# A change to a kernel

A Trainium2 kernel in raw Bass. Each change is traced through the code before it is run; then its result is given, and at the end why.

## The inputs

From the reference program:

~~~python
D_MODEL = 1024
BATCH = 1
SEQ = 256
DEPTH = 2
HEAD_DIM = 64
HG_HEADS = 4
HG_WIDTH = HG_HEADS * HEAD_DIM
HG_CHUNK = 64
ATT_HEADS = 8
ATT_KV_HEADS = 2
ATT_WIDTH = ATT_HEADS * HEAD_DIM
ATT_KV_WIDTH = ATT_KV_HEADS * HEAD_DIM
WINDOW = 128
ROPE_THETA = 10000.0
SG_GROUPS = 4
SG_WIDTH = SG_GROUPS * HEAD_DIM
SG_CHUNK = 128
MIX_WIDTH = HG_WIDTH + ATT_WIDTH + SG_WIDTH
IN_SPLITS = (HG_WIDTH, HG_WIDTH, HG_WIDTH, HG_WIDTH,
             ATT_WIDTH, ATT_KV_WIDTH, ATT_KV_WIDTH,
             SG_WIDTH, SG_WIDTH)
IN_WIDTH = sum(IN_SPLITS)
D_FF = 2816
PLE_DIM = 256
N_NORMS = 8
EPS = 1e-6
MASK_VALUE = -1e30
LB_FLOOR = 1e-30
N_META = 16
N_A_LAYERS = DEPTH // 2
N_B_LAYERS = DEPTH - N_A_LAYERS
CONV_W = 3
N_HEADS = 8
QK_NOPE_DIM = 128
QK_ROPE_DIM = 64
V_DIM = 128
Q_RANK = 384
KV_RANK = 256
Q_BLOCK = 128
N_GROUPS = 8
EXPERTS_PER_GROUP = 8
N_EXPERTS = N_GROUPS * EXPERTS_PER_GROUP
TOP_K_IN_GROUP = 2
D_EXPERT = 256
EXPERT_BLOCK = 128
NORM_EPS = 1e-6
def setup_inputs(seed=0):
    out = dict(first_inputs(seed))
    for name, value in second_inputs(seed + 1).items():
        if name != "x":
            out[name + "_2"] = value
    return out
def setup_inputs(seed=0):
    import zlib
    import numpy as np
    out = dict(_drawn_inputs(seed))
    spreads = {}
    factors = {'attn_sinks': 4.041,
     'norm_mix_g_2': 3.59,
     'norm_ffn_g_2': 3.805,
     'kv_norm_g_2': 8.0,
     'ckv_norm_g_2': 8.0,
     'cq_norm_g_2': 8.0,
     'final_norm_g_2': 2.827}
    for name, (base, spread) in spreads.items():
        noise = np.random.default_rng([zlib.crc32(name.encode()), seed]).standard_normal(out[name].shape)
        drawn = base * np.exp(spread * noise) if base else spread * noise
        out[name] = __import__('jax').numpy.asarray(drawn.astype(out[name].dtype))
    for name, factor in factors.items():
        out[name] = (out[name] * factor).astype(out[name].dtype)
    return out
~~~

## The kernel

This version passes the check below. Parts that the changes do not touch are left out, as marked.

~~~python
from contextlib import ExitStack
import numpy as np
import concourse.bass as bass
from concourse import mybir
F32 = mybir.dt.float32
I32 = mybir.dt.int32
ALU = mybir.AluOpType
ACT = mybir.ActivationFunctionType
AX = mybir.AxisListType
P = 128
D = 1024
KD = D // P
# ... lines 13 to 118 left out
class Semaphores:
    def __init__(self, sem):
# ... lines 121 to 136 left out
        self.h_upd = sem("h_upd")
# ... lines 138 to 193 left out
        self.const2_loaded = sem("const2_loaded")
# ... lines 195 to 210 left out
class MoeSemaphores:
    def __init__(self, sem):
# ... lines 213 to 219 left out
        self.xgT_ready = sem("xgT_ready")
# ... lines 221 to 229 left out
        self.added = sem("added")
def build(nc, A, out):
    ctx = ExitStack()
    with ctx:
        def sb(name, shape, dt=F32):
            return ctx.enter_context(nc.sbuf_tensor(name, shape, dt))
        S = Semaphores(lambda name: ctx.enter_context(nc.semaphore(name)))
# ... lines 237 to 249 left out
        PS = ctx.enter_context(nc.psum_tensor("PS", [P, 8, 512], F32))
        rowsf = rows[:, :, :].rearrange("p a b -> p (a b)")
        const2 = rowsf[:, 0:NCONST2]
        xT2 = rowsf[:, 1024:1024 + KD * T2].rearrange("p (k t) -> p k t", k=KD)
        def cst(name):
            o, n = CONST_AT[name]
            return const2[:, o:o + n] if name in SECOND else const[:, o:o + n]
        ident = cst("ident")
        row_at, n_rows2 = row_starts({k: A[k].shape for k in ROWS2})
# ... lines 259 to 328 left out
        def first_tables(pool):
            g_, settle = nc.gpsimd, pool.drain
            pool.wait_ge(S.small_loaded, SMALL_LOADS)
            pool.wait_ge(S.const2_loaded, 16)
# ... lines 333 to 345 left out
            for k, dst, quarter in ((k1, rope_sin, 0.0), (k2, rope_cos, np.pi / 2)):
# ... lines 347 to 354 left out
                if k is k1:
# ... lines 356 to 378 left out
        def tile2(v):
            return v.rearrange("p (a b) -> p a b", a=2)
# ... lines 381 to 383 left out
        x_in = A["x"].rearrange("o (t p) d -> p (o t) d", p=P)
# ... lines 385 to 396 left out
        M = [MoeSemaphores(lambda name: ctx.enter_context(nc.semaphore(f"moe{i}_{name}"))) for i in range(DEPTH)]
# ... lines 398 to 465 left out
        def mla_weights(sp, groups):
# ... lines 467 to 472 left out
            load(0, ring[:, 0, 0:3072], A["mla_dkv"], 2)
            load(1, ring[:, 1, 0:3072], A["mla_dq"], 2)
            load(2, ring[:, 2, 0:4096], A["mla_ukv"], 2)
            sp.wait_ge(M[0].dn_used, groups * 2 * GROUP)
            load(3, ring[:, 3, 0:4608], A["mla_uq"], 3)
            sp.wait_ge(S.mla_down_done, 6)
            wo = A["w_o_2"][0].rearrange("(k p) f -> p k f", p=P)
# ... lines 480 to 497 left out
        def mla_pe(pe):
# ... lines 499 to 507 left out
            def down(w, src, m, bank):
                for k in range(KD):
                    last = mm(PS[:, bank, 0:T2], lhsT=w[:, k, m * P:(m + 1) * P], rhs=src[:, k, :], start=k == 0, stop=k == KD - 1)
# ... lines 511 to 570 left out
            def scores(s):
# ... lines 572 to 581 left out
                if p is None:
# ... lines 583 to 595 left out
            def probs_turn(s):
                (t, p), b = STEPS[s], bank_set(s)
                pe.wait_ge(S.xn_ready, PROBS0 + s + 1)
                if p is None:
# ... lines 600 to 608 left out
            def outputs(s):
                (t, p), b = STEPS[s], bank_set(s)
                pe.wait_ge(S.mla_probsT, s + 1)
                if p is None:
# ... lines 613 to 677 left out
        KV_ITEMS = NH2 + 6
# ... lines 679 to 681 left out
        def mla_act(act):
            a_ = nc.scalar
            act.dma_start(rope_rows_, A["mla_rope"].rearrange("p (a b) -> p a b", a=2)).then_inc(S.const2_loaded, 16)
# ... lines 685 to 690 left out
            for m in range(5):
                bank = m if m < 2 else 2 + m
                act.wait_ge(S.mla_down_done, m + 1 if m < 2 else m + 2)
                a_.activation(latsq[:, m, :], PS[:, bank, 0:T2], ACT.Square).then_inc(S.mla_lat_copied, 1)
                if m == 1:
                    router_loads(act, 1)
            item = 0
            def copy(dst, w, cols_):
                nonlocal item
                bank = item % 4 if item < KV_ITEMS else 4 + (item - KV_ITEMS) % 2
                act.wait_ge(S.mla_products, item + 1)
                a_.activation(dst, PS[0:w, bank, 0:cols_], ACT.Copy).then_inc(S.mla_copied, 1)
# ... lines 703 to 712 left out
            def exps(s):
                (t, p), b = STEPS[s], 2 * (s % 4)
                act.wait_ge(S.mla_masked, s + 1)
                if p is None:
# ... lines 717 to 723 left out
            def probs_copied(s):
                (t, p), b = STEPS[s], bank_set(s)
                act.wait_ge(S.mla_probs_turned, s + 1)
                if p is None:
# ... lines 728 to 732 left out
            def outputs_copied(s):
                (t, p), b = STEPS[s], bank_set(s)
                act.wait_ge(S.mla_pv, s + 1)
                if p is None:
# ... lines 737 to 758 left out
            act.dma_start(rows[:, 3, :], A["final_norm_g_2"].unsqueeze(0).to_broadcast([P, D])).then_inc(S.final_loaded, 16)
        def mla_vec(dve):
# ... lines 761 to 785 left out
            dve.wait_ge(S.const2_loaded, 48)
            dve.wait_ge(S.mla_down_done, 3)
            def turned_by(tmp, bank):
                v_.tensor_tensor(tmp[:, 0, :], PS[:, bank, 0:T2], rope_rows_[:, 0, :], ALU.mult)
                for j in range(4):
                    a, b = 32 * j, 32 * (j ^ 1)
                    v_.tensor_tensor(tmp[a:a + 32, 1, :], PS[b:b + 32, bank, 0:T2], rope_rows_[a:a + 32, 1, :], ALU.mult)
# ... lines 793 to 818 left out
            def masked(s):
                (t, p), b, c = STEPS[s], bank_set(s), 2 * (s % 4)
                dve.wait_ge(S.mla_scores, s + 1)
                if p is None:
# ... lines 823 to 841 left out
            def scaled(s):
                (t, p), c = STEPS[s], 2 * (s % 4)
                dve.wait_ge(S.mla_probs, s + 1)
                if p is None:
# ... lines 846 to 875 left out
        def second_weights(sp, load):
            bcu = A["conv_w_in_2"][0].rearrange("(k p) f -> p k f", p=P)
# ... lines 878 to 880 left out
            w = A["conv_w_out_2"][0].rearrange("(k p) f -> p k f", p=P)
            sp.wait_ge(S.h_upd, 9)
# ... lines 883 to 890 left out
        def experts(sp, i):
            def part(e, j, n):
                src = A["expert_parts"][i][e]
# ... lines 894 to 927 left out
        def h2_copied(b, turned_at, t, n, bank, gain):
            act = nc.scalar
            act.wait_ge(S.h2_turned, H2_TURNED[b] + turned_at)
            for k in range(4):
                last = act.activation(xT[:, 4 * n + k, xcol(t)], PS[:, bank, k * P:(k + 1) * P], ACT.Copy,
                                      scale=gain[:, 4 * n + k:4 * n + k + 1])
            last.then_inc(S.h2T_act, 1)
        def h2_square(b, half_at, t, n):
            act = nc.scalar
            if half_at is not None:
# ... lines 938 to 940 left out
        def meta_copied(dve, b, turned_at, bank, outs):
            dve.wait_ge(S.h2_turned, H2_TURNED[b] + turned_at)
            for dst, gain in outs:
                last = nc.vector.tensor_tensor(dst[:, :, 0:META], PS[:, bank, 0:KD * META].rearrange("p (k w) -> p k w", w=META),
# ... lines 945 to 954 left out
        def h2_turn(b, t, n, bank, half_at):
# ... lines 956 to 958 left out
            if t == 2:
                for k in range(KD):
                    last = pe.transpose(PS[:, bank, k * META:(k + 1) * META], h[0:META, 2, k * P:(k + 1) * P], ident[0:META, 0:META])
            else:
                for k in range(4):
                    last = pe.transpose(PS[:, bank, k * P:(k + 1) * P], h[:, t, (4 * n + k) * P:(4 * n + k + 1) * P], ident)
            last.then_inc(S.h2_turned, 1)
        def meta_strips(src, w):
            for n in range(2):
                for c in range(2):
                    for j in range(4):
                        last = nc.tensor.matmul(PS[32 * j:32 * j + 32, 4 + n, :], lhsT=src[:, 2 * j + c, 0:32], rhs=w(n, 2 * j + c),
                                                start=c == 0, stop=c == 1)
                        if n == c == 1:
                            last.then_inc(S.strips_done, 1)
        def meta_fold(i, bank):
            pe = nc.tensor
            pe.wait_ge(S.const2_loaded, 32)
            pe.wait_ge(S.strips_copied, i + 1)
            for n in range(2):
                last = pe.matmul(PS[0:META, bank + n, :], lhsT=cst("fold"), rhs=strips[:, n, :], start=True, stop=True)
            last.then_inc(S.out_done, 1)
        def conv_projection(pe):
            mm = nc.tensor.matmul
            def products(t, n, ks):
                for k in ks:
                    last = mm(PS[:, 2 * t + n, :], lhsT=convT[:, k, xcol(t)], rhs=conv_out(n, k), start=k == 0, stop=k == KD - 1)
                return last
            for n in range(2):
                products(0, n, range(KD - 1))
            pe.wait_ge(S.conv_ready, KD)
            for n in range(2):
                products(0, n, [KD - 1]).then_inc(S.out_done, 1)
            meta_strips(convT, conv_out)
            products(1, 0, range(KD)).then_inc(S.out_done, 1)
            meta_fold(0, 6)
            for n in range(2):
                h2_turn(1, 0, n, n, n + 1)
            products(1, 1, range(4))
            h2_turn(1, 2, 0, 6, 4)
            h2_turn(1, 1, 0, 2, 3)
            products(1, 1, range(4, KD)).then_inc(S.out_done, 1)
        def router_products(pe, i):
            b = 2 * i + 1
            def logits(t, ks=range(KD)):
                r = META if t == 2 else P
                for k in ks:
                    last = nc.tensor.matmul(PS[0:r, 4, t * (NG + NE):(t + 1) * (NG + NE)], lhsT=xT[:, k, xcol(t)], rhs=wr[:, k, :],
                                            start=k == 0, stop=k == KD - 1)
                return last
            pe.wait_ge(M[i].router_loaded, 48)
            pe.wait_ge(S.h2T_act, H2T_ACT[b] + 2)
            logits(0)
            pe.wait_ge(S.h2T_vec, H2T_VEC[b] + 1)
            logits(2)
            pe.wait_ge(S.h2T_act, H2T_ACT[b] + 3)
            h2_turn(b, 1, 1, 3, 5)
            logits(1, range(4))
            pe.wait_ge(S.h2T_vec, H2T_VEC[b] + 2)
            logits(1, range(4, KD)).then_inc(M[i].pe_step, 1)
        def out_act(act, i, gain):
            b = 2 * i + 1
            act.wait_ge(S.strips_done, 4 * i + 4)
            nc.scalar.activation(strips, PS[:, 4:6, :], ACT.Copy).then_inc(S.strips_copied, 1)
            for n in range(2):
                h2_square(b, n + 1, 0, n)
            for n in range(2):
                h2_copied(b, n + 1, 0, n, 2 * i + n, gain)
            h2_square(b, 3, 1, 0)
            h2_square(b, 4, 2, 0)
            h2_copied(b, 4, 1, 0, 2 - 2 * i, gain)
            h2_square(b, 5, 1, 1).then_inc(S.h2_sq, 1)
        OUT_BANK = [{(0, 0): 0, (0, 1): 1, (1, 0): 2, (1, 1): 3}, {(0, 0): 6, (0, 1): 7, (1, 0): 6, (1, 1): 7}]
        FOLD_BANK = [6, 0]
        def out_added(dve, i, count, t, n):
            dve.wait_ge(S.out_done, 5 * i + count)
            c = slice(512 * n, 512 * n + 512)
            nc.vector.tensor_tensor(h[:, t, c], h[:, t, c], PS[:, OUT_BANK[i][t, n], :], ALU.add).then_inc(S.h2_half, 1)
        def out_vec(dve, i, gain):
            if i == 0:
                out_added(dve, i, 1, 0, 0)
                out_added(dve, i, 2, 0, 1)
            out_added(dve, i, 3, 1, 0)
            dve.wait_ge(S.out_done, 5 * i + 4)
            f = FOLD_BANK[i]
            nc.vector.tensor_tensor(tile2(h[0:META, 2, :]), tile2(h[0:META, 2, :]), PS[0:META, f:f + 2, :], ALU.add).then_inc(S.h2_half, 1)
            meta_copied(dve, 2 * i + 1, 3, 6, [(xT, gain)])
            out_added(dve, i, 5, 1, 1)
# ... lines 1047 to 1055 stand in the diff
            for t in range(2):
                act.wait_ge(S.h_half, 16 * DEPTH + 2 * t + 2)
# ... lines 1058 to 1063 stand in the diff
            for t in range(2):
                act.wait_ge(S.h2_half, H2_HALF[4] + t + 1)
                a_.activation(xn[:, t, :], h[:, t, :], ACT.Square, scale=1.0 / 32, accum_out=ssq[:, 0, t:t + 1]).then_inc(S.h2_sq, 1)
        def router_loads(act, i):
            with nc.allow_non_contiguous_dma(reason="short rows"):
                act.dma_start(wr[:, :, 0:NG], A["w_grp_2"][i].rearrange("(k p) f -> p k f", p=P)).then_inc(M[i].router_loaded, 16)
                act.dma_start(gk, A["norm_ffn_g_2"][i].rearrange("(p k) -> p k", k=KD)).then_inc(M[i].router_loaded, 16)
            act.dma_start(wr[:, :, NG:], A["w_exp_2"][i].rearrange("(k p) f -> p k f", p=P)).then_inc(M[i].router_loaded, 16)
        def moe_act(act, i, r):
            a_ = nc.scalar
            out_act(act, i, cols("norm_ffn_g_2", 8, 8 * i))
            act.wait_ge(S.rstd_ready, r + 1)
            act.drain()
            for t in range(3):
                w = META if t == 2 else P
                last = a_.activation(xn[0:w, t, :].rearrange("p (k c) -> p k c", k=KD),
                                     h[0:w, t, :].rearrange("p (c k) -> p k c", k=KD), ACT.Copy, scale=rs[0:w, t:t + 1])
            last.then_inc(S.xn2_ready, 1)
            act.wait_ge(M[i].vec_step, 1)
            a_.activation(r8[2], r8[1], ACT.Exp).then_inc(M[i].act_step, 1)
            act.wait_ge(M[i].vec_step, 2)
            a_.activation(r1[4], r1[3], ACT.Exp).then_inc(M[i].act_step, 1)
            act.wait_ge(M[i].routed, 1)
            groups = act.value_load(ng[0:1, 0:1], min_val=NE // GROUP, max_val=MAX_GROUPS)
            act.sem_inc(M[i].y_copied, 2)
            act.preload_act_table_set("silu_and_others")
            with act.Fori(0, groups) as g:
                act.wait_ge(gu_used[i][1], g * GROUP + GROUP)
                act.wait_ge(M[i].hidden, g + 1)
                a_.activation(sl, PS[:, 2, 0:DE], ACT.Silu).then_inc(M[i].silu, 1)
                act.wait_ge(M[i].hid_turned, g + 1)
                a_.activation(weightsT, PS[:, 4, 0:T2], ACT.Copy)
                a_.activation(hidT, PS[:, 3, 0:2 * P].rearrange("p (f c) -> p f c", f=2), ACT.Copy).then_inc(M[i].hidT_ready, 1)
                for n in range(2):
                    act.wait_ge(M[i].dn_used, g * 2 * GROUP + GROUP * (n + 1))
                    a_.activation(ysb[:, 512 * n:512 * n + 512], PS[:, 4 + n, :], ACT.Copy).then_inc(M[i].y_copied, 1)
        def second_vec(dve, rstd):
            v_, settle = nc.vector, dve.drain
            v_.memset(zp[:, :, 0:2], 0.0)
            gain = cols("norm_mix_g_2", 8)
            meta_copied(dve, 0, 3, 4, [(xT, gain)])
            last_quarter(dve, 0, 5, gain)
            h2_rstd(dve, 0, 28)
            for t in range(3):
                w = META if t == 2 else P
                last = v_.tensor_scalar(diag3[0:w, t, 0:w], ident[0:w, 0:w], rs[0:w, t:t + 1], None, ALU.mult)
            last.then_inc(S.diag_ready, 1)
            dve.wait_ge(S.r_done, 3 * DEPTH + 1)
            v_.tensor_copy(rb3, PS[:, 7, 0:T2])
            settle()
            v_.tensor_tensor(rb3sq, rb3, rb3, ALU.mult)
            settle()
            for x in range(KD):
                b = x % 2
                dve.wait_ge(S.conv_products, x + 1)
                v_.tensor_tensor(cb[:, b, 1, :], PS[:, 3 * b + 1, 0:T2], rb3sq, ALU.mult)
                v_.tensor_tensor(cb[:, b, 0, :], PS[:, 3 * b, 0:T2], rb3, ALU.mult)
                settle()
                v_.tensor_tensor(zp[:, b, 2:], cb[:, b, 1, :], PS[:, 3 * b + 2, 0:T2], ALU.mult)
                settle()
                w = [cols("conv_w_2", 1, 8 * k + x) for k in range(3)]
                v_.tensor_scalar(cy[:, b, :], zp[:, b, 0:T2], w[0], None, ALU.mult)
                settle()
                for k in (1, 2):
                    v_.scalar_tensor_tensor(cy[:, b, :], zp[:, b, k:k + T2], w[k], cy[:, b, :], ALU.mult, ALU.add)
                    settle()
                v_.tensor_tensor(convT[:, x, :], cy[:, b, :], cb[:, b, 0, :], ALU.mult).then_inc(S.conv_ready, 1)
            moe_vec(dve, 0, 29)
            mla_vec(dve)
            moe_vec(dve, 1, 33)
            for t in range(2):
                dve.wait_ge(S.h2_sq, 5 + t)
                v_.tensor_scalar(ms[:, t:t + 1], ssq[:, 0, t:t + 1], EPS, None, ALU.add).then_inc(S.ms_ready, 1)
            dve.wait_ge(S.final_loaded, 128)
            for t in range(2):
                dve.wait_ge(S.rstd_ready, 35 + t)
                v_.scalar_tensor_tensor(xn[:, t, :], h[:, t, :], rs[:, t:t + 1], rows[:, 3, :], ALU.mult, ALU.mult).then_inc(S.out_ready, 1)
        def moe_vec(dve, i, r):
            v_, settle = nc.vector, dve.drain
            dve.wait_ge(S.const2_loaded, 32)
# ... lines 1144 to 1171 left out
                w = META if t == 2 else P
                v_.tensor_scalar(lg2[0:w, t, :], PS[0:w, 4, t * (NG + NE):(t + 1) * (NG + NE)], rs[0:w, t:t + 1], None, ALU.mult)
            settle()
            gl8 = lg2[:, :, 0:NG]
            v_.tensor_reduce(r1[0], gl8, AX.X, ALU.max)
            settle()
            v_.tensor_tensor(r8[1], gl8, b8(r1[0]), ALU.subtract).then_inc(M[i].vec_step, 1)
            first_of(r8[3], gl8, r1[0], r8[0], r1[1])
            settle()
            tmp = e1.rearrange("p t (e g) -> p t e g", e=8)
            v_.tensor_tensor(tmp, lg2[:, :, NG:].rearrange("p t (g e) -> p t e g", g=NG),
                             r8[3].unsqueeze(2).to_broadcast([P, 3, 8, 8]), ALU.mult)
            settle()
            v_.tensor_reduce(r8[4], tmp, AX.X, ALU.add)
            settle()
            v_.tensor_reduce(r1[1], r8[4], AX.X, ALU.max)
            settle()
            first_of(r8[5], r8[4], r1[1], r8[0], r1[2])
            settle()
            v_.scalar_tensor_tensor(r8[6], r8[5], -1e30, r8[4], ALU.mult, ALU.add)
            settle()
            v_.tensor_reduce(r1[2], r8[6], AX.X, ALU.max)
            settle()
            v_.tensor_tensor(r1[3], r1[2], r1[1], ALU.subtract).then_inc(M[i].vec_step, 1)
            first_of(r8[7], r8[6], r1[2], r8[0], r1[5])
            v_.tensor_tensor(r8[8], r8[3], b8(cst("valid")), ALU.mult)
            settle()
            for dst, one in ((e1, r8[5]), (e2, r8[7])):
                v_.tensor_tensor(dst.rearrange("p t (g e) -> p t g e", g=NG), r8[8].unsqueeze(3).to_broadcast([P, 3, 8, 8]),
                                 one.unsqueeze(2).to_broadcast([P, 3, 8, 8]), ALU.mult)
            settle()
            v_.tensor_tensor(msel, e1, e2, ALU.add)
            settle()
            v_.tensor_tensor(sums[:, 3, :], msel[:, 0, :], msel[:, 1, :], ALU.add)
            settle()
            v_.tensor_tensor(sums[:, 4, :], sums[:, 3, :], msel[:, 2, :], ALU.add).then_inc(M[i].vec_step, 1)
            v_.tensor_tensor(tab, e12, first_slot.unsqueeze(1).unsqueeze(1).to_broadcast([P, 2, 3, NE]), ALU.mult)
            settle()
            v_.tensor_reduce(slot6, tab, AX.X, ALU.add)
            settle()
            rank = PS[:, 6, 0:192].rearrange("p (t e) -> p t e", t=3).unsqueeze(1).to_broadcast([P, 2, 3, NE])
            dve.wait_ge(M[i].pe_step, 2)
            v_.tensor_tensor(tab, e12, rank, ALU.mult)
            settle()
            v_.tensor_reduce(rank6, tab, AX.X, ALU.add)
            settle()
            v_.tensor_scalar(over6, rank6, float(BLK), float(BLK * MAX_BLOCKS), ALU.is_ge, ALU.mult)
            v_.tensor_tensor(pos.rearrange("p (a t) -> p a t", a=2), rank6, slot6, ALU.add)
            settle()
            v_.tensor_tensor(pos.rearrange("p (a t) -> p a t", a=2), pos.rearrange("p (a t) -> p a t", a=2), over6, ALU.add)
            settle()
            first_selection()
            cnt = PS[:, 6, 192:256]
            v_.tensor_tensor(thr, cnt.unsqueeze(2).to_broadcast([P, NE, 8]),
                             cst("block_starts").unsqueeze(1).to_broadcast([P, NE, 8]), ALU.is_gt)
            settle()
            v_.tensor_reduce(nextra, thr, AX.X, ALU.add)
            settle()
            v_.tensor_tensor_scan(xend, cst("ones")[:, 0:NE], nextra, 0.0, ALU.mult, ALU.add)
            settle()
            v_.tensor_tensor(dg, xend, ident[:, 0:NE], ALU.mult)
            v_.tensor_scalar(cmpk, iota[:, 0:8], float(GROUP), xend[:, NE - 1:NE], ALU.mult, ALU.is_lt)
            settle()
            v_.tensor_reduce(endcol, dg, AX.X, ALU.add)
            v_.tensor_reduce(ngf, cmpk, AX.X, ALU.add)
            settle()
            v_.tensor_scalar(cmpe[0:NE, :], iota[0:NE, 0:32], endcol[0:NE, :], None, ALU.is_ge).then_inc(M[i].vec_step, 1)
            v_.tensor_scalar(ngf, ngf, float(NE // GROUP), None, ALU.add)
            v_.tensor_copy(eid[:, 0:NE], iota[:, 0:NE])
            settle()
            v_.tensor_copy(ng, ngf)
            v_.tensor_scalar(ng_last, ngf, -1.0, None, ALU.add)
            v_.tensor_tensor(xstart, xend, nextra, ALU.subtract)
            def selection():
                v_.tensor_scalar(pos, pos, -float(P), None, ALU.add)
                settle()
                first_selection()
            def weights():
                for t in range(3):
                    v_.tensor_scalar(weights_[:, t, :], iota, pos[:, t:t + 1], wgt[0][:, t:t + 1], ALU.is_equal, ALU.mult)
# ... lines 1252 to 1262 stand in the diff
                    dve.wait_ge(M[i].selected, 2 * n + half + 1)
                    v_.tensor_tensor(xgT[:, ks], PS[:, half, :].rearrange("p (k w) -> p k w", w=P),
                                     gk[:, ks].unsqueeze(2).to_broadcast([P, HALF, P]), ALU.mult).then_inc(M[i].xgT_ready, 1)
            gathered(0, 0)
            dve.wait_ge(M[i].pe_step, 3)
            v_.tensor_scalar(eid[:, NE:NE + 32], PS[:, 7, 0:32], float(NE - 1), None, ALU.min).then_inc(M[i].routed, 1)
            dve.wait_ge(M[i].act_step, 2)
            v_.tensor_reduce(r1[6], r8[2], AX.X, ALU.add)
            v_.tensor_scalar(r1[7], r1[4], 1.0, None, ALU.add)
            settle()
            v_.tensor_tensor(r1[6], r1[6], r1[7], ALU.mult)
            settle()
            v_.reciprocal(wgt[0], r1[6])
            settle()
            v_.tensor_tensor(wgt[1], wgt[0], r1[4], ALU.mult)
            gathered(0, 1)
            v_.memset(ysb, 0.0)
            v_.memset(weightsT, 0.0)
            settle()
            dve.sem_inc(M[i].hidden, 1)
            dve.sem_inc(M[i].added, 1)
            v_.scalar_tensor_tensor(extra_slot, xstart, float(BLK), first_slot, ALU.mult, ALU.subtract)
            settle()
            v_.tensor_scalar(extra_slot, extra_slot, float(BLK * (NE - 1)), None, ALU.add)
            settle()
            v_.tensor_tensor(tab, e12, extra_slot.unsqueeze(1).unsqueeze(1).to_broadcast([P, 2, 3, NE]), ALU.mult)
            v_.tensor_scalar(over6, rank6, float(BLK), None, ALU.is_ge)
            settle()
            v_.tensor_reduce(extra6, tab, AX.X, ALU.add)
            v_.tensor_tensor(pos.rearrange("p (a t) -> p a t", a=2), rank6, slot6, ALU.add)
            settle()
            v_.tensor_tensor(extra6, extra6, over6, ALU.mult)
            settle()
            v_.tensor_tensor(pos.rearrange("p (a t) -> p a t", a=2), pos.rearrange("p (a t) -> p a t", a=2), extra6, ALU.add)
            settle()
            dve.wait_ge(M[i].routed, 1)
            groups = dve.value_load(ng[0:1, 0:1], min_val=NE // GROUP, max_val=MAX_GROUPS)
            final = dve.value_load(ng_last[0:1, 0:1], min_val=NE // GROUP - 1, max_val=MAX_GROUPS - 1)
            dve.wait_ge(S.xn2_ready, i + 1)
            def group(g, is_last):
                dve.wait_ge(M[i].y_copied, 2 * g + 2)
# ... lines 1304 to 1315 stand in the diff
                group(g, False)
            group(final, True)
            for t, banks in ((0, 6), (1, 0), (2, 2))[0:3 - i]:
                dve.wait_ge(M[i].combined, 3 * groups + t + 1)
                if i == 0 and t < 2:
                    for n in range(2):
                        c = slice(512 * n, 512 * n + 512)
                        v_.tensor_tensor(h[:, t, c], h[:, t, c], PS[:, banks + n, :], ALU.add).then_inc(S.h2_half, 1)
                else:
                    w = META if t == 2 else P
                    v_.tensor_tensor(tile2(h[0:w, t, :]), tile2(h[0:w, t, :]), PS[0:w, banks:banks + 2, :],
                                     ALU.add).then_inc(S.h2_half, 1)
        def second_pe(pe, loaded, dense):
            mm = nc.tensor.matmul
            for u, (t, n) in enumerate(((0, 0), (0, 1), (2, 0), (1, 0), (1, 1))):
                if t < 2:
                    pe.wait_ge(S.h_half, 16 * DEPTH + 2 * t + n + 1)
                h2_turn(0, t, n, 2 * t + n, None)
            pe.wait_ge(S.h2T_act, 3)
            pe.wait_ge(S.h2T_vec, 2)
            for x in range(KD):
                slot, j, b = x // 2, x % 2, x % 2
                w = ring[:, slot, :].rearrange("p (s k f) -> p s k f", s=3, k=KD)
                if j == 0:
                    loaded(16, slot)
                if x >= 2:
                    pe.wait_ge(S.conv_ready, x - 1)
                for s in range(3):
                    for k in range(KD):
                        last = mm(PS[:, 3 * b + s, 0:T2], lhsT=w[:, s, k, j * P:(j + 1) * P], rhs=xT[:, k, :],
                                  start=k == 0, stop=k == KD - 1)
                    if x == 0 and s == 1:
                        pe.wait_ge(S.diag_ready, 3 * DEPTH + 1)
                        for t in range(3):
                            r = META if t == 2 else P
                            spread_ = mm(PS[:, 7, xcol(t)], lhsT=cst("ones")[0:r, :], rhs=diag3[0:r, t, 0:r], start=True, stop=True)
                        spread_.then_inc(S.r_done, 1)
                last.then_inc(S.conv_products, 1)
                if j == 1:
                    pe.drain().then_inc(slot_free[0][slot], 1)
            pe.wait_ge(S.final_loaded, 112)
            pe.wait_ge(S.conv_ready, KD - 1)
            conv_projection(pe)
            router_products(pe, 0)
            moe_pe(pe, 0)
            mla_pe(pe)
            router_products(pe, 1)
            moe_pe(pe, 1)
        def dense_rows(src, w, bank, t, width, kk, at=0):
            rows_ = META if t == 2 else P
            for k in range(kk):
                last = nc.tensor.matmul(PS[0:rows_, bank, at:at + width], lhsT=src[:, k, xcol(t)], rhs=w[:, k, 0:width],
                                        start=k == 0, stop=k == kk - 1)
            return last
        def moe_pe(pe, i):
            mm = nc.tensor.matmul
            def warm(n):
                for _ in range(n):
                    mm(PS[:, 5, :], lhsT=ident, rhs=const[:, WARM:WARM + 512], start=True, stop=True)
            warm(9)
            pe.wait_ge(M[i].vec_step, 3)
            mm(PS[:, 6, 192:256], lhsT=cst("ones"), rhs=sums[:, 4, :], start=True, stop=True)
            mm(PS[:, 6, 0:64], lhsT=cst("before"), rhs=msel[:, 0, :], start=True, stop=True)
            mm(PS[:, 6, 64:192], lhsT=cst("before"), rhs=sums[:, 1:3, :], start=True, stop=False)
            last = mm(PS[:, 6, 64:192], lhsT=cst("ones"), rhs=sums[:, 0:4:3, :], start=False, stop=True)
            last.then_inc(M[i].pe_step, 1)
            warm(4)
            def select(n, half):
                if half == 0:
                    pe.wait_ge(M[i].onehot_ready, n)
                for k in range(HALF * half, HALF * half + HALF):
                    for t in range(3):
                        w = META if t == 2 else P
                        last = mm(PS[:, half, (k % HALF) * P:(k % HALF + 1) * P], lhsT=xn[0:w, t, k * P:(k + 1) * P],
                                  rhs=onehot[0:w, t, :], start=t == 0, stop=t == 2)
                last.then_inc(M[i].selected, 1)
            pe.wait_ge(S.xn2_ready, i + 1)
            select(1, 0)
            pe.wait_ge(M[i].vec_step, 4)
            mm(PS[:, 7, 0:32], lhsT=cst("ones")[0:NE, :], rhs=cmpe[0:NE, :], start=True, stop=True).then_inc(M[i].pe_step, 1)
            select(1, 1)
# ... lines 1397 to 1406 stand in the diff
                    last = mm(PS[0:w, bank + c, :], lhsT=weightsT[:, P * t:P * t + w], rhs=ysb[:, c * 512:(c + 1) * 512],
                              start=True, stop=True)
                last.then_inc(M[i].combined, 1)
            gu = [ring[:, j, 0:2 * PART].rearrange("p (k w) -> p k w", k=KD) for j in range(GROUP)]
            def hidden_turn(g):
                pe.wait_ge(M[i].hidden, g + 2)
                for f in range(2):
                    last = nc.tensor.transpose(PS[:, 3, f * P:(f + 1) * P], hid2[:, f * P:(f + 1) * P], ident)
                pe.wait_ge(M[i].weights_ready, g + 1)
                for t in range(3):
                    w = META if t == 2 else P
                    last = nc.tensor.transpose(PS[:, 4, P * t:P * t + w], weights_[0:w, t, :], ident[0:w, 0:w])
                last.then_inc(M[i].hid_turned, 1)
            def group(g, is_last):
                for half in range(2):
                    pe.wait_ge(M[i].xgT_ready, 2 * g + half + 1)
                    pe.wait_ge(gu_loaded[i][half], g * 64 + 64)
                    for k in range(HALF * half, HALF * half + HALF):
                        for j in range(GROUP):
                            last = mm(PS[BLK * j:BLK * (j + 1), 2, :], lhsT=xgT[:, k, j * BLK:(j + 1) * BLK],
                                      rhs=gu[j][:, k, :], start=k == 0, stop=k == KD - 1)
# ... lines 1428 to 1435 stand in the diff
                    combine(g, 1)
                    select(g + 2, 1)
                    combine(g, 2)
                hidden_turn(g)
                pe.wait_ge(M[i].hidT_ready, g + 1)
                pe.wait_ge(M[i].dn_loaded, g * 64 + 64)
                for n in range(2):
                    for f in range(2):
                        for j in range(GROUP):
                            w = ring[:, j, 4096:6144].rearrange("p (f n) -> p f n", f=2)
                            last = mm(PS[BLK * j:BLK * (j + 1), 4 + n, :], lhsT=hidT[:, f, j * BLK:(j + 1) * BLK],
                                      rhs=w[:, f, n * 512:(n + 1) * 512], start=f == 0, stop=f == 1)
                            if f == 1:
                                last.then_inc(M[i].dn_used, 1)
            with pe.Fori(0, final) as g:
                group(g, False)
            group(final, True)
            for t, bank in ((0, 6), (1, 0), (2, 2))[0:3 - i]:
                combine(groups, t, bank)
        @block.sync
        def _(sp):
            sp.dma_start(const[:, 0:CONST_FIRST], A["const_table"][:, 0:CONST_FIRST]).then_inc(S.const_loaded, 16)
            sp.dma_start(gT1[:, :], A["norm_gains"].rearrange("l n (k c) -> (l n k) c", c=P)).then_inc(S.const_loaded, 16)
            sp.dma_start(h[:, 0:2, :], x_in).then_inc(S.h_loaded, 16)
            def load(use, slot, parts):
                assert len(parts) == 3
                sp.wait_ge(unit_free[slot], use + 1)
                for dst, src in parts:
                    sp.dma_start(dst, src).then_inc(unit_loaded[slot], 16)
            def load_first(parts):
                for (dst, src), counted in zip(parts, (unit_loaded[0], unit_loaded[0], S.final_loaded)):
                    sp.dma_start(dst, src).then_inc(counted, 16)
            def kparts(slot, w, c0, n, splits=(0, 3, 6, 8)):
                dst = slot_w(slot, KD, n)
                src = w.rearrange("o (k p) f -> p (o k) f", p=P)
                return [(dst[:, a:b, :], src[:, a:b, c0:c0 + n]) for a, b in zip(splits, splits[1:])]
            def ff_parts(slot, gu, down, u):
                g = gu.rearrange("o (k p) f -> p (o k) f", p=P)
                v = ring[:, slot, 0:4096].rearrange("p (s k f) -> p s k f", s=2, k=KD)
                dn = ring[:, slot, 4096:6144].rearrange("p (j n) -> p j n", j=2)
                return [(v[:, 0], g[:, :, bass.ds(u * 256, 256)]),
                        (v[:, 1], g[:, :, bass.ds(u * 256 + D_FF, 256)]),
                        (dn, down[:, bass.ds(u * 256, 256), :].rearrange("o (j p) n -> p (o j) n", p=P))]
            def ffn(l, u0, gu, down):
                gu, down = A[gu][bass.ds(l, 1)], A[down][bass.ds(l, 1)]
                first = l == u0 == 0
                if first:
                    load_first(ff_parts(0, gu, down, 0))
                    for u in range(1, SLOTS):
                        load(0, u, ff_parts(u, gu, down, u))
                with sp.Fori(int(first), FF_UNITS // SLOTS) as it:
                    for j in range(SLOTS):
                        load(USES * l + it + (u0 + j) // SLOTS, (u0 + j) % SLOTS,
                             ff_parts((u0 + j) % SLOTS, gu, down, SLOTS * it + j))
                for u in range(SLOTS * (FF_UNITS // SLOTS), FF_UNITS):
                    load(USES * l + (u0 + u) // SLOTS, (u0 + u) % SLOTS,
                         ff_parts((u0 + u) % SLOTS, gu, down, u))
            for l in range(DEPTH):
                ffn(l, U_FFN1, "ffn1_gate_up", "ffn1_down")
                for i, (c0, n) in enumerate(IN_COLS):
                    u = U_IN + i
                    load(USES * l + u // SLOTS, u % SLOTS,
                         kparts(u % SLOTS, A["w_in"][bass.ds(l, 1)], c0, n))
                for i in range(2):
                    u = U_OUT + i
                    load(USES * l + u // SLOTS, u % SLOTS,
                         kparts(u % SLOTS, A["w_out_rows"][bass.ds(l, 1)], 512 * i, 512))
                ffn(l, U_FFN2, "ffn2_gate_up", "ffn2_down")
                s = U_PLE % SLOTS
                proj = A["ple_proj"][bass.ds(l, 1)].rearrange("o (k p) n -> p (o k) n", p=P)
                load(USES * l + U_PLE // SLOTS, s, [
                    (ring[:, s, 0:D], proj[:, 0, :]), (ring[:, s, D:2 * D], proj[:, 1, :]),
                    (ring[:, s, 2 * D:2 * D + 512].rearrange("p (t d) -> p t d", t=2),
                     A["p"][bass.ds(l, 1), 0].rearrange("o (t p) d -> p (o t) d", p=P))])
                for i in range(2):
                    u = U_PLE + 1 + i
                    load(USES * l + u // SLOTS, u % SLOTS,
                         kparts(u % SLOTS, A["ple_gate"][bass.ds(l, 1)], 512 * i, 512))
            second_weights(sp, load)
            for t in range(2):
# ... lines 1516 to 1519 left out
        def _(pool):
# ... lines 1521 to 1528 left out
            for l in range(DEPTH):
                pool.wait_ge(S.h_upd, 4 * l + 1)
# ... lines 1531 to 1533 left out
                for i in range(4):
                    nc_.dma_start(rows[:, i, :], A["norm_gains"][bass.ds(l, 1), 2 * i + 1, :].to_broadcast([P, D])).then_inc(S.rows_loaded, 16)
                nc_.dma_start(sgw[:, :, :], A["sg_spatial_w"][bass.ds(l, 1)].rearrange("o g t s -> t (o g) s")).then_inc(S.rows_loaded, 16)
                with nc.allow_non_contiguous_dma(reason="512 words"):
                    nc_.dma_start(sgb[:, :], A["sg_spatial_b"][bass.ds(l, 1)].rearrange("o g t -> t (o g)")).then_inc(S.rows_loaded, 16)
                nc_.dma_start(lng[:, :], A["sg_ln_gain"][bass.ds(l, 1), :].to_broadcast([P, 256])).then_inc(S.rows_loaded, 16)
                nc_.dma_start(hgn[:, :], A["hgrn_norm_gain"][bass.ds(l, 1), :].to_broadcast([P, HD])).then_inc(S.rows_loaded, 16)
                nc_.dma_start(sinks[:, :], A["attn_sinks"][bass.ds(l, 1), :].to_broadcast([P, 8])).then_inc(S.rows_loaded, 16)
# ... lines 1542 to 1557 left out
        def _(act):
# ... lines 1559 to 1705 left out
            with nc.allow_non_contiguous_dma(reason="a few hundred words, once"):
                act.dma_start(posi, A["positions"].rearrange("o (t p) -> p (o t)", p=P)).then_inc(S.small_loaded, 16)
            for name in ROWS2:
                r0, ap = row_at[name], A[name]
# ... lines 1710 to 1713 left out
            act.dma_start(h[0:META, 2, :], A["meta_tokens_2"]).then_inc(S.small_loaded, 16)
            act.preload_act_table_set("silu_and_others")
            act.wait_ge(S.gl_ready, 1)
            for l in range(DEPTH):
                h_copied(4 * l, 64 * l)
                if l == 0:
                    act.dma_start(const[:, CONST_FIRST:], A["const_table"][:, CONST_FIRST:]).then_inc(S.const2_loaded, 16)
# ... lines 1721 to 1733 left out
        def _(dve):
            v_ = nc.vector
            settle = dve.drain
            def rstd(r, n, width, sums=None, sq=None):
                dve.wait_ge(S.square_done, (r - POWS * DEPTH + 2 * DEPTH if sq is None else sq) + 1)
                if sums is not None:
# ... lines 1740 to 1743 left out
            def post(l, i, n0, factor, src, made=None):
# ... lines 1745 to 1749 left out
                def gained(u):
                    if made is None:
# ... lines 1752 to 1772 left out
                if made is None:
# ... lines 1774 to 1779 left out
                dve.drain().then_inc(S.h_upd, 1)
# ... lines 1781 to 1788 left out
            def spread(n, bank):
# ... lines 1790 to 1793 left out
                v_.tensor_copy(rb[:, :], PS[:, bank, 0:2 * P])
# ... lines 1795 to 1990 left out
            dve.drain().then_inc(S.h_upd, 1)
# ... lines 1992 to 2022 left out
        def _(pe):
# ... lines 2024 to 2035 left out
            def spread(n, bank):
                pe.wait_ge(S.diag_ready, n + 1)
                for t in range(2):
                    last = mm(PS[:, bank, t * P:(t + 1) * P], lhsT=cst("ones"), rhs=diag[:, t, :], start=True, stop=True)
# ... lines 2040 to 2096 left out
            def dense(slot, w, bank, t, width, src=xT, kk=KD, at=0):
                for k in range(kk):
                    last = mm(PS[:, bank, at:at + width], lhsT=src[:, k, xcol(t)], rhs=w[:, k, 0:width],
                              start=k == 0, stop=k == kk - 1)
                return last
            def mixer(l):
# ... lines 2103 to 2122 left out
                def columns(u, t, bank, ks, wait=0):
# ... lines 2124 to 2126 left out
                    for k in ks:
                        last = mm(PS[:, bank, :], lhsT=xT[:, k, xcol(t)], rhs=wu[:, k, :], start=k == 0, stop=k == KD - 1)
# ... lines 2129 to 2335 left out
def kernel(**inputs):
# ... lines 2337 to 2343 left out
    arrays["const_table2"] = CONSTS2
# ... lines 2345 to 2353 left out
~~~

## The check

Each version is built for the chip and then run in the instruction-level simulator with its race detector on. The run must end, and the outputs must be finite and agree with the reference within bounds. A version can fail by a data race, a semaphore race, a deadlock, NaN or inf, wrong values, a read of memory that it has not written, or a refusal by the build. The simulator fills memory that was never written with NaN and refuses most reads of bytes that still belong to an earlier tile.

## Change 1, to the kernel above

~~~diff
--- before.py
+++ after.py
@@ -1047,9 +1047,6 @@
             last_quarter(dve, 2 * i + 1, 5, gain)
         def second_act(act):
             a_ = nc.scalar
-            act.wait_ge(S.h_upd, 9)
-            act.dma_start(const2, A["const_table2"]).then_inc(S.const2_loaded, 16)
-            router_loads(act, 0)
             gain = cols("norm_mix_g_2", 8)
             for u, (t, n) in ((1, (0, 0)), (2, (0, 1)), (4, (1, 0))):
                 h2_copied(0, u, t, n, 2 * t + n, gain)
@@ -1058,6 +1055,9 @@
                 for n in range(2):
                     h2_square(0, None, t, n)
             h2_square(0, None, 2, 0).then_inc(S.h2_sq, 1)
+            act.wait_ge(S.h_upd, 9)
+            act.dma_start(const2, A["const_table2"]).then_inc(S.const2_loaded, 16)
+            router_loads(act, 0)
             moe_act(act, 0, 29)
             mla_act(act)
             moe_act(act, 1, 33)
@@ -1252,11 +1252,12 @@
                     v_.tensor_scalar(weights1[:, t, :], iota, pos[:, 3 + t:4 + t], wgt[1][:, t:t + 1], ALU.is_equal, ALU.mult)
                 settle()
                 v_.tensor_tensor(weights_, weights_, weights1, ALU.add).then_inc(M[i].weights_ready, 1)
-            def add_outputs(g):
-                for t in range(3):
+            def add_outputs(g, tiles=(0, 1, 2), banks=(6, 6, 6)):
+                for t in tiles:
                     w = META if t == 2 else P
                     dve.wait_ge(M[i].combined, 3 * g + t + 1)
-                    v_.tensor_tensor(tile2(h[0:w, t, :]), tile2(h[0:w, t, :]), PS[0:w, 6:8, :], ALU.add).then_inc(M[i].added, 1)
+                    v_.tensor_tensor(tile2(h[0:w, t, :]), tile2(h[0:w, t, :]), PS[0:w, banks[t]:banks[t] + 2, :],
+                                     ALU.add).then_inc(M[i].added, 1)
             def gathered(n, only=None):
                 for half in range(2) if only is None else (only,):
                     ks = slice(HALF * half, HALF * half + HALF)
@@ -1304,12 +1305,14 @@
                 weights()
                 settle()
                 if is_last:
-                    add_outputs(g)
+                    add_outputs(g, (0, 1), (6, 0))
                 else:
                     selection()
                 dve.wait_ge(M[i].silu, g + 1)
                 v_.tensor_tensor(hid2, sl, PS[:, 2, DE:2 * DE], ALU.mult).then_inc(M[i].hidden, 1)
-                if not is_last:
+                if is_last:
+                    add_outputs(g, (2,))
+                else:
                     add_outputs(g)
                     gathered(g + 1)
             with dve.Fori(0, final) as g:
@@ -1397,10 +1400,10 @@
             pe.wait_ge(M[i].routed, 1)
             groups = pe.value_load(ng[0:1, 0:1], min_val=NE // GROUP, max_val=MAX_GROUPS)
             final = pe.value_load(ng_last[0:1, 0:1], min_val=NE // GROUP - 1, max_val=MAX_GROUPS - 1)
-            def combine(n, t, bank=6):
+            def combine(n, t, bank=6, adds=None):
                 w = META if t == 2 else P
                 if bank == 6:
-                    pe.wait_ge(M[i].added, 3 * n + t + 1)
+                    pe.wait_ge(M[i].added, 3 * n + (t if adds is None else adds) + 1)
                 for c in range(2):
                     if t == 0:
                         pe.wait_ge(M[i].y_copied, 2 * n + c + 1)
@@ -1428,8 +1431,11 @@
                             if k % HALF == HALF - 1:
                                 last.then_inc(gu_used[i][half], 1)
                     if is_last and half == 0:
-                        for t in range(3):
-                            combine(g, t)
+                        combine(g, 0)
+                        pe.wait_ge(M[i].xgT_ready, 2 * g + 2)
+                        combine(g, 1, 0)
+                if is_last:
+                    combine(g, 2, 6, 1)
                 if not is_last:
                     combine(g, 0)
                     select(g + 2, 0)
~~~

### Trace

1. The hunks in order.
 - `second_act`, first lines: the wait on `S.h_upd` 9, the `const2` DMA and `router_loads(act, 0)` leave the start of the function.
 - `second_act`, after the squares: the same three lines return before `moe_act(act, 0, 29)`. They touch `rows` through `const2`, `wr`, `gk`, `S.const2_loaded` and `M[0].router_loaded`.
 - `add_outputs` takes `tiles` and `banks`; PSUM base becomes `banks[t]`.
 - DVE `group`, last: tiles 0 and 1 are added from banks 6 and 0 before the silu wait, tile 2 from bank 6 after `hid2`.
 - `combine` takes `adds`, which replaces `t` in the wait on `added`.
 - PE `group`, last: tile 0 goes to banks 6-7, tile 1 to banks 0-1 after a new wait on `xgT_ready`, tile 2 to banks 6-7 after both halves.

2. Moved DMAs: who reads the data, and is it waited for? `const2` is waited for by `meta_fold` and `moe_vec`, both at `const2_loaded` 32. `router_products` waits for `router_loaded` 48. The increments on the Act queue keep their order: 16 (the rest of `const`), 32 (`const2`), then the rope rows to 48 in `mla_act`. The targets 16, 32 and 48 therefore meet the same DMAs as before. `wr` and `gk` are written later than before, and their printed readers are still gated.

3. Could the later issue close a cycle? Between old and new place Act runs `h2_copied(0, u, ...)`, which waits on `h2_turned`, and the squares, which wait on `h_half` up to 16 * 2 + 4 = 36. PE produces `h2_turned` in `second_pe` after `h_half` 33 and up, with `ident`. `ident` also serves the first program, and no wait on `const2_loaded` 32 precedes those transposes in the printed lines. The first printed PE wait needing `const2` is `meta_fold`, after the conv products. Its feeders (`diag_ready`, `conv_ready`) come through `h2_sq`, which Act raises on the last square, before the moved block. No cycle appears.

4. What did the removed early wait on `h_upd` 9 protect? It kept Act's copies and squares behind the last drain of the first program on DVE. Now `h2_copied` can write `xT[:, k, xcol(0)]` while DVE still updates tile 1. The printed readers of `xT` in the first program are PE matmuls. The copy waits on `h2_turned`, raised by a transpose later on PE; the Trainium skill states that matmuls complete in program order, so earlier readers are finished. Act's bank reads also follow that transpose.

5. The squares read `h[:, t]` after `act.wait_ge(S.h_half, 16 * DEPTH + 2 * t + 2)`, that is 34 for tile 0 and 36 for tile 1. By the indices `second_pe` uses, each value stands for a finished half. The body of `h2_square` is left out, so its scratch output is unseen; a clash of that output with DVE's last update cannot be shown from the printed lines. The `const2` write over `rows` still sits behind `h_upd` 9, so the gains read by that update stay intact.

6. Counts of `added`: DVE's `dve.sem_inc(M[i].added, 1)` gives 1, and three adds per group give 3g + 1 at the start of group g. Trips: g = 0 starts at 1, g = 7 at 22, and for final = 15 it starts at 46. In non-last groups `add_outputs(g)` uses `(0, 1, 2)` and `(6, 6, 6)`, and `combine` has `adds` None, so nothing changes there.

7. Last group, g = 15, on PE. `combine(g, 0)` waits for `added` 46, which holds, writes banks 6-7 and raises `combined` to 46. Then `xgT_ready` 32 is awaited: two per gathered index, 0 to 15, makes 32 exactly, and the last comes from `gathered(g + 1)` in group 14. Do any reads of banks 0 and 1 remain? That increment sits on the read of `PS[:, half, :]` for half 1, after half 0, so both banks are read out. No further `select` runs in a last group. `combine(g, 1, 0)` writes banks 0-1; `combined` becomes 47.

8. DVE side of that group: tile 0 waits for 3 * 15 + 1 = 46, reads `PS[..., 6:8]` and raises `added` to 47. Tile 1 waits for 47, reads `PS[..., 0:2]` and raises 48. Both are raised by PE before half 1, so neither wait needs anything DVE has yet to do. The silu then needs `gu_used` from half 1, which PE reaches without waiting on these adds.

9. `combine(g, 2, 6, 1)` waits for 3 * 15 + 1 + 1 = 47. Is 47 enough to reuse banks 6-7? The increment to 47 is tile 0's, the last reader of those banks; tile 1 reads 0-1 instead. So the lower target is right. `combined` becomes 48, which `add_outputs(g, (2,))` awaits, reading the default bank 6 and raising `added` to 49. It follows `hid2` on DVE, while PE's `combine` needs only 47, raised before the silu wait. No loop of waits.

10. Operands that a late `combine(g, 2)` still reads: `weightsT` and `ysb` of group 14. Act rewrites `weightsT` after `hid_turned` 16, which `hidden_turn` raises later on PE; Act rewrites `ysb` after `dn_used` of this group, later still. In-order matmul completion closes both. `hid2` is now written before tile 2 is added, but `combined` 46 already shows that PE has passed the previous `hidden_turn`, the reader of the old `hid2`.

11. Tail: groups = 16. `combine(groups, 0, 6)` waits for `added` 49, met only after all three adds. `combine(groups, 1, 0)` has no wait of its own, yet stands behind that one on PE, so tile 1's read of banks 0-1 is over. `combined` 49 and 50 are what DVE waits for with `3 * groups + t + 1`. For i = 1 only tiles 0 and 1 follow.

12. Bank overlap during the last group: Act uses banks 2, 3, 4 and 5, and DVE reads 2 for `hid2`. No engine but PE then DVE touches 0-1 or 6-7, each pair ordered above. Operands keep their shapes, `PS[0:w, 0:2, :]` being two banks like `6:8`, with one PSUM input on DVE.

13. Weighing: no wait count fails and no wait loop forms. The riskiest new access is the write of tile 1 into banks 0-1, closed by `pe.wait_ge(M[i].xgT_ready, 2 * g + 2)`. The reuse of bank 6 is closed by the `added` target 3g + 2. The remaining doubt is Act's earlier start in `second_act`, where `h2_square` is unseen. The forecast is a pass.

Verdict before the run: it passes the check (chance of passing: 86 in 100).

### Result

The version passed the check. It also gave the right result on a Trainium2 chip.

## Why change 1 passed

A near version failed with a data race:

~~~text
PsumBankConflict: PSUM bank conflict (core 0): PE WRITE(PS) and the earlier DVE READ(PS) both use PSUM bank 1, partitions 0-31, and nothing orders them: the earlier instruction is DVE instruction #1052 and engine PE is only synchronized with DVE instructions through #1051.
Prior Instruction I-3287 : DVE TensorTensor wait:S[moe0_selected]>=R[DVE_tmp_3284] out=[dt.float32@arena_set+4912:[[12288, 128], [1, 512]]] in=[dt.float32@PS_set+512:[[4096, 128], [1, 512]], dt.float32@arena_set+12284:[[12288, 128], [1, 4], [0, 128]]] op=AluOpType.mult  update:S[moe0_xgT_ready]++1
[cut]
~~~

From that version to this one:

~~~diff
--- before.py
+++ after.py
@@ -1433,4 +1433,5 @@
                     if is_last and half == 0:
                         combine(g, 0)
+                        pe.wait_ge(M[i].xgT_ready, 2 * g + 2)
                         combine(g, 1, 0)
                 if is_last:
~~~

The easiest place to break is PE's last group, where `combine(g, 1, 0)` sends tile 1 to banks 0 and 1. DVE's `gathered(g + 1)` in the group before reads those banks, one `half` each. In half 0 the loop has waited only for `xgT_ready` 2g + 1, which covers the read of bank 0. The `added` wait in `combine(g, 0)` does not help, because `add_outputs(g)` runs before `gathered(g + 1)`. The added `pe.wait_ge(M[i].xgT_ready, 2 * g + 2)` covers bank 1, since the half 1 read itself carries that increment.

The near version lacks only that line. Its message names the DVE read at `PS_set+512`, bank 1, updating `moe0_xgT_ready`, as #1052, with PE synchronized only through #1051. That read is the half 1 gather, and #1051 is likely the half 0 gather. The PE instruction is not printed; it is likely the `c` = 1 matmul of `combine(g, 1, 0)`.

The rule comes from the message and from the Trainium skill's page on PSUM: a TensorE write and a VectorE read of one bank and quadrant must be ordered, since the chip raises a collision error when the two fall at the same time. The near version on a chip: not run.

Banks 6 and 7 are reused safely by `combine(g, 2, 6, 1)`: its target 3g + 2 is met by tile 0's add.

The trace in hindsight. The forecast was right. Step 7 decided it: `xgT_ready` 2 * 15 + 2 = 32 equals two increments for each of the 16 gathers, and the last sits on the read of bank 1. The near version's message confirms that this wait is needed. Recounted for g = 15: `added` 46, 47, 48, 49 and `combined` 46, 47, 48, then 49, 50 and, for i = 0, 51 in the tail. The counts that steps 6 to 11 give agree, but step 11 stops at 50: for i = 0 the tail also combines tile 2 into banks 2-3, and DVE waits for 51. No other step is found wanting. Step 5 left one doubt on omitted lines, the scratch output of `h2_square`, which now runs before the moved `h_upd` wait. The race detector's pass settles it for this run in the simulator, and the chip gave the right result.

To carry over. When a matmul output is moved to PSUM banks that another engine empties in halves, check that a wait covers the read of every bank written, not only the first half's, before the first write to that bank.
